# A change to a kernel

A Trainium2 kernel in Tile. Each change is traced through the code before it is run; then its result is given, and at the end why.

## The inputs

From the reference program:

~~~python
D_MODEL = 1024
BATCH = 1
SEQ = 256
DEPTH = 1
D_MIX = D_MODEL
D_POOL = D_MIX // 2
D_ATTN = D_MIX - D_POOL
POOL_WINDOWS = (2, 4, 8, 16)
N_POOL_GROUPS = len(POOL_WINDOWS)
POOL_GROUP_DIM = D_POOL // N_POOL_GROUPS
HEAD_DIM = 64
N_HEADS = D_ATTN // HEAD_DIM
DILATION_PAIRS = ((128, 1), (512, 4), (2048, 16))
Q_BLOCK = 128
D_PROJ_IN = D_POOL + 3 * D_ATTN
D_FF = 2816
N_MOD = 9
EPS = 1e-6
DEPTH_2 = 2
N_MIXERS = 2
N_HEADS_2 = D_MODEL // HEAD_DIM
MIX_WIDTH = N_HEADS_2 * HEAD_DIM
N_KV_A = max(1, N_HEADS_2 // 8)
N_KV_B = max(1, N_HEADS_2 // 4)
WINDOW = 128
MOBA_BLOCK = 256
MOBA_TOPK = 3
MOBA_Q_CHUNK = 16
ROPE_THETA = 10000.0
NORM_EPS = 1e-5
NEG = -1e30
N_LAYERS_A = (DEPTH_2 + 1) // 2
N_LAYERS_B = DEPTH_2 // 2
IN_A = 2 * MIX_WIDTH + 2 * N_KV_A * HEAD_DIM
IN_B = 2 * MIX_WIDTH + 2 * N_KV_B * HEAD_DIM
_drawn_inputs = setup_inputs
def setup_inputs(seed=0):
    out = dict(first_inputs(seed))
    for name, value in second_inputs(seed + 1).items():
        if name != "x":
            out[name + "_2"] = value
    return out
def setup_inputs(seed=0):
    import zlib
    import numpy as np
    out = dict(_drawn_inputs(seed))
    spreads = {}
    factors = {'b_ada': 2.69,
     'g_ffn1': 7.367,
     'g_mix': 4.872,
     'pool_scale': 5.284,
     'g_ffn2': 7.279,
     'norm_g_2': 8.0,
     'sinks_a_2': 5.317,
     'final_g_2': 2.943}
    for name, (base, spread) in spreads.items():
        noise = np.random.default_rng([zlib.crc32(name.encode()), seed]).standard_normal(out[name].shape)
        drawn = base * np.exp(spread * noise) if base else spread * noise
        out[name] = jnp.asarray(drawn.astype(out[name].dtype))
    for name, factor in factors.items():
        out[name] = (out[name] * factor).astype(out[name].dtype)
    return out
~~~

## The kernel

This version passes the check below.

~~~python
from contextlib import ExitStack
import concourse.bass as bass
import concourse.tile as tile
from concourse import mybir
from concourse._compat import with_exitstack
F32 = mybir.dt.float32
F32R = mybir.dt.float32r
AF = mybir.ActivationFunctionType
OP = mybir.AluOpType
AX = mybir.AxisListType
S = 256
D = 1024
NCH = 11
@with_exitstack
def tile_two_blocks(ctx: ExitStack, tc: tile.TileContext, a, out: bass.AP):
    nc = tc.nc
    pe, act, dve, pool, sp = nc.tensor, nc.scalar, nc.vector, nc.gpsimd, nc.sync
    const = ctx.enter_context(tc.tile_pool(name="const", bufs=1))
    resid = ctx.enter_context(tc.tile_pool(name="resid", bufs=1))
    wraw = ctx.enter_context(tc.tile_pool(name="wraw", bufs=5))
    whi = ctx.enter_context(tc.tile_pool(name="whi", bufs=8))
    wlo = ctx.enter_context(tc.tile_pool(name="wlo", bufs=8))
    p4 = ctx.enter_context(tc.tile_pool(name="p4", bufs=12))
    p2 = ctx.enter_context(tc.tile_pool(name="p2", bufs=24))
    gtp = ctx.enter_context(tc.tile_pool(name="gtp", bufs=2))
    small = ctx.enter_context(tc.tile_pool(name="small", bufs=32))
    ps_mm = ctx.enter_context(tc.tile_pool(name="ps_mm", bufs=4, space=bass.MemoryType.PSUM))
    ps_tp = ctx.enter_context(tc.tile_pool(name="ps_tp", bufs=2, space=bass.MemoryType.PSUM))
    ps_sc = ctx.enter_context(tc.tile_pool(name="ps_sc", bufs=2, space=bass.MemoryType.PSUM))
    def b4(shape, dt=F32):
        return p4.tile(shape, dt, tag="b4", name="b4")
    def b2(shape, dt=F32):
        return p2.tile(shape, dt, tag="b2", name="b2")
    def sm(n):
        return small.tile([128, 16], F32, tag="sm", name="sm")[:, :n]
    def psum_mm():
        return ps_mm.tile([128, 512], F32, tag="mm", name="mm")
    def psum_tp():
        return ps_tp.tile([128, 4, 128], F32, tag="tp", name="tp")
    def psum_sc():
        return ps_sc.tile([128, 512], F32, tag="sc", name="sc")
    def cload(shape, src, name):
        t = const.tile(shape, F32, name=name)
        sp.dma_start(t, src)
        return t
    def row_bcast(src_row, n):
        return bass.AP(tensor=src_row.tensor, offset=src_row.offset, ap=[[0, 128], [1, n]])
    flip = [0]
    def evac(out, in_):
        flip[0] ^= 1
        if flip[0]:
            act.activation(out=out, in_=in_, func=AF.Copy)
        else:
            dve.tensor_copy(out, in_)
    def wload(src):
        raw = wraw.tile([128, 1024], F32, tag="raw", name="raw")
        sp.dma_start(raw, src)
        hi = whi.tile([128, 1024], F32R, tag="hi", name="hi")
        act.activation(out=hi, in_=raw, func=AF.Copy)
        lo = wlo.tile([128, 1024], F32R, tag="lo", name="lo")
        dve.tensor_tensor(out=lo, in0=raw, in1=hi.bitcast(F32), op=OP.subtract)
        return hi, lo
    def mm3(o, xh, xl, wh, wl, start, stop):
        pe.matmul(o, lhsT=xh, rhs=wh, start=start, stop=False)
        pe.matmul(o, lhsT=xh, rhs=wl, start=False, stop=False)
        pe.matmul(o, lhsT=xl, rhs=wh, start=False, stop=stop)
    h = [resid.tile([128, D], F32, name=f"h{t}") for t in range(2)]
    cT = cload([128, 8], a["c"], "cT")
    sp.dma_start(h[0], a["x"][0:128])
    sp.dma_start(h[1], a["x"][128:256])
    ident = cload([128, 128], a["ident"], "ident")
    bcol = cload([128, 3, 2, 8], a["b_col"], "bcol")
    gcol = cload([128, 5, 8], a["g_col"], "gcol")
    neg_half = const.tile([128, 1], F32, name="neg_half")
    pool.memset(neg_half, -0.5)
    ones = const.tile([128, 128], F32, name="ones")
    pool.memset(ones, 1.0)
    cs = const.tile([128, 8], F32, name="cs")
    act.activation(out=cs, in_=cT, func=AF.Silu)
    late = {}
    def load_late():
        late["rope"] = cload([128, 2, 3, 32], a["rope"], "rope")
        late["mask"] = cload([128, 2, 256], a["mask"], "mask")
        late["pscale"] = cload([128, 4], a["pool_scale"], "pscale")
        sk = const.tile([128, 16], F32, name="sinks")
        sp.dma_start(sk, row_bcast(a["sinks"], 16))
        late["sinks"] = sk
    def ada_units(chunk):
        acc = b4([128, 1024])
        for k in range(8):
            raw = wraw.tile([128, 1024], F32, tag="raw", name="raw")
            sp.dma_start(raw, a["w_ada"][chunk, k])
            if k == 0:
                dve.tensor_scalar(acc, raw, cs[:, 0:1], None, op0=OP.mult)
            else:
                dve.scalar_tensor_tensor(
                    out=acc, in0=raw, scalar=cs[:, k:k + 1], in1=acc, op0=OP.mult, op1=OP.add
                )
            if k < 7:
                yield None
        yield acc
    def ada_cols(acc):
        o = small.tile([128, 16], F32, tag="sm", name="sm")
        for hf in range(2):
            tp = psum_tp()
            for j in range(4):
                pe.transpose(tp[:, j, :], acc[:, hf * 512 + j * 128: hf * 512 + (j + 1) * 128], ident)
            dve.tensor_reduce(out=o[:, hf * 4:hf * 4 + 4], in_=tp, op=OP.add, axis=AX.X)
        return o[:, 0:8]
    A = [const.tile([128, 8], F32, name=f"A{i}") for i in range(3)]
    SH = [const.tile([128, 8], F32, name=f"SH{i}") for i in range(3)]
    GT = {}
    def fin_sh(i, acc):
        dve.tensor_tensor(out=SH[i], in0=ada_cols(acc), in1=bcol[:, i, 0], op=OP.add)
    def fin_sc(i, acc):
        t = sm(8)
        dve.tensor_tensor(out=t, in0=ada_cols(acc), in1=bcol[:, i, 1], op=OP.add)
        dve.scalar_tensor_tensor(out=A[i], in0=t, scalar=1.0, in1=gcol[:, i], op0=OP.add, op1=OP.mult)
    def fin_gt(i, acc):
        f = 1.0 if i == 1 else 0.5
        br = b4([128, 1024])
        sp.dma_start(br, row_bcast(a["b_ada"][3 * i + 2], 1024))
        g = gtp.tile([128, 1024], F32, tag="gt", name="gt")
        for hf in range(2):
            sl = slice(hf * 512, hf * 512 + 512)
            ps = psum_sc()
            pe.matmul(ps, lhsT=ones, rhs=acc[:, sl], start=True, stop=True)
            dve.tensor_tensor(out=g[:, sl], in0=br[:, sl], in1=ps, op=OP.add)
            if f != 1.0:
                dve.tensor_scalar(g[:, sl], g[:, sl], f, None, op0=OP.mult)
        GT[i] = g
    def ada_task(kind, i):
        chunk = 3 * i + {"sh": 0, "sc": 1, "gt": 2}[kind]
        for acc in ada_units(chunk):
            if acc is not None:
                {"sh": fin_sh, "sc": fin_sc, "gt": fin_gt}[kind](i, acc)
            yield
    def chain(*tasks):
        for k, i in tasks:
            yield from ada_task(k, i)
    def rms(ss0, ss1, eps):
        v = sm(1)
        dve.scalar_tensor_tensor(out=v, in0=ss0, scalar=eps, in1=ss1, op0=OP.add, op1=OP.add)
        r = sm(1)
        pool.tensor_tensor(out=r, in0=v, in1=neg_half, op=OP.pow)
        return r
    def sumsq(src, hf):
        junk = b2([128, 512])
        ss = sm(1)
        act.activation(out=junk, in_=src[:, hf * 512:hf * 512 + 512], func=AF.Square,
                       scale=1.0 / 32.0, accum_out=ss)
        return ss
    def split_T(src, scale=None, shift=None):
        tp = psum_tp()
        for j in range(4):
            pe.transpose(tp[:, j, :], src[:, j * 128:(j + 1) * 128], ident)
        hi = b2([128, 4, 128], F32R)
        lo = b2([128, 4, 128], F32R)
        if scale is None:
            act.activation(out=hi, in_=tp, func=AF.Copy)
            dve.tensor_tensor(out=lo, in0=tp, in1=hi.bitcast(F32), op=OP.subtract)
            return hi, lo
        n = b2([128, 4, 128])
        for j in range(4):
            if shift is None:
                dve.tensor_scalar(n[:, j], tp[:, j], scale[:, j:j + 1], None, op0=OP.mult)
            else:
                dve.tensor_scalar(n[:, j], tp[:, j], scale[:, j:j + 1], shift[:, j:j + 1],
                                  op0=OP.mult, op1=OP.add)
        act.activation(out=hi, in_=n, func=AF.Copy)
        dve.tensor_tensor(out=lo, in0=n, in1=hi.bitcast(F32), op=OP.subtract)
        return hi, lo
    def norm_T(src, rstd, scale, shift):
        res = []
        for hf in range(2):
            xh = b2([128, 512])
            dve.tensor_scalar(xh, src[:, hf * 512:hf * 512 + 512], rstd, None, op0=OP.mult)
            res.append(split_T(xh, scale[:, hf * 4:hf * 4 + 4],
                               None if shift is None else shift[:, hf * 4:hf * 4 + 4]))
        return res
    def proj(nT, units, n):
        ps = psum_mm()
        kpu = 1024 // n
        for k in range(8):
            hi, lo = units[k // kpu]
            hi = hi.rearrange("p (k n) -> p k n", n=n)[:, k % kpu]
            lo = lo.rearrange("p (k n) -> p k n", n=n)[:, k % kpu]
            xh, xl = nT[k // 4]
            mm3(ps[:, :n], xh[:, k % 4], xl[:, k % 4], hi, lo, k == 0, k == 7)
        return ps[:, :n]
    def down(w, xT, nk, defer, epilogue, step=None):
        acc = [[psum_mm() for _ in range(2)] for _ in range(2)]
        def go(t, k, u):
            xh, xl = xT(t, k)
            hi, lo = u
            for x, w_, st, sp_ in ((xh, hi, k == 0, False), (xh, lo, False, False),
                                   (xl, hi, False, k == nk - 1)):
                for hf in range(2):
                    pe.matmul(acc[t][hf], lhsT=x, rhs=w_[:, hf * 512:hf * 512 + 512],
                              start=st, stop=sp_)
        for k in range(nk - defer):
            u = wload(w[k])
            for t in range(2):
                go(t, k, u)
            if step is not None:
                step(k)
        us = [wload(w[k]) for k in range(nk - defer, nk)]
        for t in range(2):
            for k in range(nk - defer, nk):
                go(t, k, us[k - nk + defer])
            epilogue(t, acc[t])
    def residual(t, acc, gate):
        ss = []
        for hf in range(2):
            sl = slice(hf * 512, hf * 512 + 512)
            if gate is not None:
                tmp = b2([128, 512])
                dve.tensor_tensor(out=tmp, in0=gate[:, sl], in1=acc[hf], op=OP.mult)
                dve.tensor_tensor(out=h[t][:, sl], in0=h[t][:, sl], in1=tmp, op=OP.add)
            else:
                dve.tensor_tensor(out=h[t][:, sl], in0=h[t][:, sl], in1=acc[hf], op=OP.add)
            ss.append(sumsq(h[t], hf))
        return ss
    def ffn(nT, wgu, wdn, epilogue, side, per_chunk):
        hT = []
        for c in range(NCH):
            us = [wload(wgu[c, u]) for u in range(4)]
            hc = (b2([128, 2, 256], F32R), b2([128, 2, 256], F32R)) if False else b4([128, 2, 2, 256], F32R)
            hT.append(hc)
            for t in range(2):
                ps = proj(nT[t], us, 512)
                s = small_row.tile([128, 256], F32, tag="silu", name="silu")
                act.activation(out=s, in_=ps[:, 0:256], func=AF.Silu)
                f = small_row.tile([128, 256], F32, tag="ff", name="ff")
                dve.tensor_tensor(out=f, in0=s, in1=ps[:, 256:512], op=OP.mult)
                tp = psum_tp()
                for j in range(2):
                    pe.transpose(tp[:, j, :], f[:, j * 128:(j + 1) * 128], ident)
                sl = slice(t * 128, t * 128 + 128)
                act.activation(out=hc[:, 0, :, sl], in_=tp[:, 0:2], func=AF.Copy)
                dve.tensor_tensor(out=hc[:, 1, :, sl], in0=tp[:, 0:2],
                                  in1=hc[:, 0, :, sl].bitcast(F32), op=OP.subtract)
            for _ in range(per_chunk):
                next(side, None)
        def xT(t, k):
            sl = slice(t * 128, t * 128 + 128)
            return hT[k // 2][:, 0, k % 2, sl], hT[k // 2][:, 1, k % 2, sl]
        for _ in side:
            pass
        down(wdn, xT, 22, 6, epilogue)
    small_row = ctx.enter_context(tc.tile_pool(name="small_row", bufs=2))
    def rope_apply(ps, nh, t):
        n = nh * 64
        cos = late["rope"][:, t, 0].unsqueeze(1).unsqueeze(1).to_broadcast([128, nh, 2, 32])
        v = ps.rearrange("p (h e i) -> p h e i", h=nh, e=2)
        t1 = b2([128, 512])[:, :n].rearrange("p (h e i) -> p h e i", h=nh, e=2)
        t2 = b2([128, 512])[:, :n].rearrange("p (h e i) -> p h e i", h=nh, e=2)
        dve.tensor_tensor(out=t1, in0=v, in1=cos, op=OP.mult)
        for e in range(2):
            sn = late["rope"][:, t, 1 + e].unsqueeze(1).to_broadcast([128, nh, 32])
            dve.tensor_tensor(out=t2[:, :, e], in0=v[:, :, 1 - e], in1=sn, op=OP.mult)
        dve.tensor_tensor(out=t1, in0=t1, in1=t2, op=OP.add)
        return t1.rearrange("p h e i -> p (h e i)")
    def q_prep(ps, t, rope):
        src = rope_apply(ps, 8, t) if rope else ps
        v = src.rearrange("p (h d) -> p h d", h=8)
        hl = b4([128, 8, 2, 64], F32R)
        act.activation(out=hl[:, :, 0], in_=v, func=AF.Copy)
        dve.tensor_tensor(out=hl[:, :, 1], in0=v, in1=hl[:, :, 0].bitcast(F32), op=OP.subtract)
        qT = b4([128, 8, 128], F32R)
        for g in range(2):
            tp = psum_tp()
            for j in range(4):
                pe.transpose(tp[:, j, :],
                             hl[:, g * 4 + j].rearrange("p a d -> p (a d)").bitcast(F32), ident)
            evac(qT[:, g * 4:g * 4 + 4], tp)
        return qT
    def k_prep(ps, nk, t, rope, kT):
        src = rope_apply(ps, nk, t) if rope else ps
        v = src.rearrange("p (h d) -> p h d", h=nk)
        for g in range((nk + 3) // 4):
            m = min(4, nk)
            vb = v[:, g * 4:g * 4 + m].unsqueeze(2).to_broadcast([128, m, 2, 64])
            kh = b2([128, 4, 2, 64], F32R)[:, :m]
            kl = b2([128, 4, 2, 64], F32R)[:, :m]
            act.activation(out=kh, in_=vb, func=AF.Copy)
            dve.tensor_tensor(out=kl, in0=vb, in1=kh.bitcast(F32), op=OP.subtract)
            for part, kk in enumerate((kh, kl)):
                tp = psum_tp()
                for j in range(m):
                    pe.transpose(tp[:, j, :], kk[:, j].rearrange("p a d -> p (a d)").bitcast(F32), ident)
                evac(kT[g][part][:, :m, t * 128:t * 128 + 128], tp[:, :m])
    def attn_batch(kind, t, qT, h0, i0, nh, grp, kT, v, o):
        nk = 128 * (t + 1)
        nb = t + 1
        ps = psum_sc().rearrange("p (h k) -> p h k", k=nk)
        for i in range(nh):
            kv = (h0 + i0 + i) // grp
            for part in range(2):
                pe.matmul(ps[:, i], lhsT=qT[:, i0 + i], rhs=kT[kv // 4][part][:, kv % 4, 0:nk],
                          start=part == 0, stop=part == 1)
        s = b2([128, 512]).rearrange("p (h k) -> p h k", k=nk)
        if kind == "dil":
            bias = late["dil"][(h0 + i0) // 4][:, (h0 + i0) % 4:(h0 + i0) % 4 + nh, 256 - nk:]
        else:
            bias = late["mask"][:, 0 if kind == "slide" else 1, 256 - nk:].unsqueeze(1).to_broadcast(
                [128, nh, nk])
        dve.tensor_tensor(out=s, in0=ps, in1=bias, op=OP.add)
        mx = sm(nh)
        dve.tensor_reduce(out=mx, in_=s, op=OP.max, axis=AX.X)
        nm = sm(nh)
        sk = late["sinks"][:, h0 + i0:h0 + i0 + nh]
        if kind == "slide":
            dve.scalar_tensor_tensor(out=mx, in0=mx, scalar=0.125, in1=sk, op0=OP.mult, op1=OP.max)
            dve.tensor_scalar(nm, mx, -1.0, None, op0=OP.mult)
        else:
            dve.tensor_scalar(nm, mx, -0.125, None, op0=OP.mult)
        den = sm(nh)
        for i in range(nh):
            act.activation(out=s[:, i], in_=s[:, i], func=AF.Exp, bias=nm[:, i:i + 1], scale=0.125,
                           accum_out=den[:, i:i + 1])
        if kind == "slide":
            es = sm(nh)
            dve.tensor_tensor(out=es, in0=sk, in1=nm, op=OP.add)
            act.activation(out=es, in_=es, func=AF.Exp)
            dve.tensor_tensor(out=den, in0=den, in1=es, op=OP.add)
        rd = sm(nh)
        dve.reciprocal(out=rd, in_=den)
        tp = psum_tp()
        for i in range(nh):
            for b in range(nb):
                pe.transpose(tp[:, i * nb + b, :], s[:, i, b * 128:(b + 1) * 128], ident)
        pT = b2([128, 4, 128])
        evac(pT, tp)
        po = psum_sc()[:, :nh * 64].rearrange("p (h d) -> p h d", d=64)
        for i in range(nh):
            kv = (h0 + i0 + i) // grp
            for b in range(nb):
                pe.matmul(po[:, i], lhsT=pT[:, i * nb + b], rhs=v[b][:, kv * 64:kv * 64 + 64],
                          start=b == 0, stop=b == nb - 1)
        dve.tensor_tensor(out=o[:, i0:i0 + nh], in0=po,
                          in1=rd.unsqueeze(2).to_broadcast([128, nh, 64]), op=OP.mult)
    def attn(kind, t, qT, h0, grp, kT, v):
        o = b2([128, 8, 64])
        nh = 4 // (t + 1)
        for i0 in range(0, 8, nh):
            attn_batch(kind, t, qT, h0, i0, nh, grp, kT, v, o)
        return o
    def mixer(nT, epilogue, side):
        load_late()
        late["dil"] = []
        kT = [(b4([128, 4, 256], F32R), b4([128, 4, 256], F32R)) for _ in range(2)]
        qT, v, u = [None, None], [None, None], [None, None]
        def chunk(c):
            us = [wload(a["w_in"][c, i]) for i in range(4)]
            for t in range(2):
                yield t, proj(nT[t], us, 512)
                next(side, None)
        for t, ps in chunk(0):
            k_prep(ps, 8, t, False, kT)
        for t, ps in chunk(1):
            qT[t] = q_prep(ps, t, False)
        for g in range(2):
            d = b4([128, 4, 256])
            sp.dma_start(d, a["dil"][g])
            late["dil"].append(d)
        for t, ps in chunk(2):
            v[t] = b2([128, 512])
            evac(v[t], ps)
        o = [attn("dil", t, qT[t], 0, 1, kT, v) for t in range(2)]
        for t, ps in chunk(3):
            u[t] = b2([128, 512])
            evac(u[t], ps)
        wp = b2([128, 4, 128])
        sp.dma_start(wp, a["w_pool"])
        pm = [b4([128, 4, 256]), b2([128, 4, 128])]
        sp.dma_start(pm[0], a["pm0"])
        sp.dma_start(pm[1], a["pm1"])
        yT = b4([128, 4, 256])
        yh = b4([128, 4, 256], F32R)
        yl = b4([128, 4, 256], F32R)
        for g in range(4):
            ps = psum_sc()[:, 0:256]
            pe.matmul(ps, lhsT=u[0][:, g * 128:(g + 1) * 128], rhs=pm[0][:, g], start=True, stop=False)
            pe.matmul(ps[:, 128:], lhsT=u[1][:, g * 128:(g + 1) * 128], rhs=pm[1][:, g],
                      start=False, stop=True)
            pooled = b2([128, 256])
            evac(pooled, ps)
            ps2 = psum_sc()[:, 0:256]
            pe.matmul(ps2, lhsT=wp[:, g], rhs=pooled, start=True, stop=True)
            dve.tensor_scalar(yT[:, g], ps2, late["pscale"][:, g:g + 1], None, op0=OP.mult)
        act.activation(out=yh, in_=yT, func=AF.Copy)
        dve.tensor_tensor(out=yl, in0=yT, in1=yh.bitcast(F32), op=OP.subtract)
        oT = [split_T(o[t].rearrange("p h d -> p (h d)")) for t in range(2)]
        def xT(t, k):
            if k < 4:
                sl = slice(t * 128, t * 128 + 128)
                return yh[:, k, sl], yl[:, k, sl]
            return oT[t][0][:, k - 4], oT[t][1][:, k - 4]
        for _ in side:
            pass
        down(a["w_out"], xT, 8, 6, epilogue)
    def layer(kind, nT, win, nkv, wout, epilogue):
        grp = 16 // nkv
        kT = [(b4([128, 4, 256], F32R), b4([128, 4, 256], F32R))]
        v = [None, None]
        qT = {}
        oT = {}
        def chunk(c, n):
            us = [wload(win[c][i]) for i in range(n * 8 // 1024)]
            for t in range(2):
                yield t, proj(nT[t], us, n)
        for t, ps in chunk(0, nkv * 128):
            k_prep(ps[:, :nkv * 64], nkv, t, True, kT)
            v[t] = b2([128, 512])
            evac(v[t][:, :nkv * 64], ps[:, nkv * 64:])
        for c in range(2):
            for t, ps in chunk(1 + c, 512):
                qT[c, t] = q_prep(ps, t, True)
        o = {}
        gz = {}
        def zc(c):
            for t, ps in chunk(3 + c, 512):
                e = b2([128, 512])
                act.activation(out=e, in_=ps, func=AF.Exp, scale=-1.0)
                dve.tensor_scalar(e, e, 1.0, None, op0=OP.add)
                dve.reciprocal(out=e, in_=e)
                dve.tensor_tensor(out=e, in0=e, in1=ps, op=OP.mult)
                gz[c, t] = e
        def heads(c):
            for t in range(2):
                o[c, t] = attn(kind, t, qT[c, t], 8 * c, grp, kT, v)
        heads(0)
        zc(0)
        heads(1)
        zc(1)
        for t in range(2):
            for c in range(2):
                ov = o[c, t].rearrange("p h d -> p (h d)")
                dve.tensor_tensor(out=ov, in0=ov, in1=gz[c, t], op=OP.mult)
                oT[c, t] = split_T(ov)
        def xT(t, k):
            hi, lo = oT[k // 4, t]
            return hi[:, k % 4], lo[:, k % 4]
        down(wout, xT, 8, 6, epilogue)
    side0 = chain(("sc", 0), ("sh", 0))
    for _ in side0:
        pass
    nT = {}
    for t in range(2):
        ss = [sumsq(h[t], hf) for hf in range(2)]
        nT[t] = norm_T(h[t], rms(ss[0], ss[1], 1e-6), A[0], SH[0])
    def mod_epilogue(i):
        def ep(t, acc):
            ss = residual(t, acc, GT[i])
            if i < 2:
                nT[t] = norm_T(h[t], rms(ss[0], ss[1], 1e-6), A[i + 1], SH[i + 1])
            else:
                r = rms(ss[0], ss[1], 1e-6)
                for hf in range(2):
                    sl = slice(hf * 512, hf * 512 + 512)
                    dve.scalar_tensor_tensor(out=h[t][:, sl], in0=h[t][:, sl], scalar=r,
                                             in1=late["gfin"][:, sl], op0=OP.mult, op1=OP.mult)
                s2 = [sumsq(h[t], hf) for hf in range(2)]
                nT[t] = norm_T(h[t], rms(s2[0], s2[1], 1e-5), gcol[:, 3], None)
        return ep
    ffn(dict(nT), a["w1_gu"], a["w1_down"], mod_epilogue(0),
        chain(("gt", 0), ("sc", 1), ("sh", 1), ("gt", 1)), 3)
    mixer(dict(nT), mod_epilogue(1), chain(("sc", 2), ("sh", 2)))
    late["gfin"] = gtp.tile([128, 1024], F32, tag="gt", name="gfin")
    sp.dma_start(late["gfin"], row_bcast(a["g_final"], 1024))
    ffn(dict(nT), a["w2_gu"], a["w2_down"], mod_epilogue(2), chain(("gt", 2)), 1)
    def ep_a(t, acc):
        ss = residual(t, acc, None)
        nT[t] = norm_T(h[t], rms(ss[0], ss[1], 1e-5), gcol[:, 4], None)
    layer("slide", dict(nT), a["w_in_a"], 2, a["w_out2"][0], ep_a)
    fg = gtp.tile([128, 1024], F32, tag="gt", name="fg")
    sp.dma_start(fg, row_bcast(a["final_g"], 1024))
    def ep_b(t, acc):
        ss = residual(t, acc, None)
        r = rms(ss[0], ss[1], 1e-5)
        for hf in range(2):
            sl = slice(hf * 512, hf * 512 + 512)
            o = b2([128, 512])
            dve.scalar_tensor_tensor(out=o, in0=h[t][:, sl], scalar=r, in1=fg[:, sl],
                                     op0=OP.mult, op1=OP.mult)
            sp.dma_start(out[t * 128:t * 128 + 128, sl], o)
    layer("moba", dict(nT), a["w_in_b"], 4, a["w_out2"][1], ep_b)
def _layouts(i):
    import numpy as np
    def C(x):
        return np.ascontiguousarray(x)
    def units(w):
        n = w.shape[1]
        r = 1024 // n
        return C(w.reshape(8 // r, r, 128, n).transpose(0, 2, 1, 3).reshape(8 // r, 128, 1024))
    def gate_up(g, u):
        g = g.reshape(4, 2, 128, NCH, 256)
        u = u.reshape(4, 2, 128, NCH, 256)
        w = np.stack([g, u], axis=4)
        return C(w.transpose(3, 0, 2, 1, 4, 5).reshape(NCH, 4, 128, 1024))
    d = {}
    d["x"] = C(i["x"].reshape(256, 1024))
    d["c"] = C(i["c"].reshape(8, 128).T)
    d["w_ada"] = C(i["w_ada"].reshape(8, 128, 9, 1024).transpose(2, 0, 1, 3))
    b = i["b_ada"].reshape(9, 1024)
    d["b_ada"] = C(b)
    d["b_col"] = C(b.reshape(3, 3, 8, 128)[:, 0:2].transpose(3, 0, 1, 2))
    g = np.stack([i["g_ffn1"].reshape(-1), i["g_mix"].reshape(-1), i["g_ffn2"].reshape(-1),
                  i["norm_g_2"][0], i["norm_g_2"][1]])
    d["g_col"] = C(g.reshape(5, 8, 128).transpose(2, 0, 1))
    d["w1_gu"] = gate_up(i["w1_gate"][0], i["w1_up"][0])
    d["w1_down"] = C(i["w1_down"].reshape(22, 128, 1024))
    d["w2_gu"] = gate_up(i["w2_gate"][0], i["w2_up"][0])
    d["w2_down"] = C(i["w2_down"].reshape(22, 128, 1024))
    w = i["w_in"][0]
    d["w_in"] = C(np.stack([units(w[:, o:o + 512]) for o in (1024, 512, 1536, 0)]))
    d["w_pool"] = C(i["w_pool"][0].transpose(1, 0, 2))
    d["pool_scale"] = C(i["pool_scale"].reshape(4, 128).T)
    d["w_out"] = C(i["w_out"].reshape(8, 128, 1024))
    w = i["w_in_a_2"][0]
    d["w_in_a0"] = units(w[:, 1024:1280])
    d["w_in_a1"] = C(np.stack([units(w[:, o:o + 512]) for o in (0, 512, 1280, 1792)]))
    w = i["w_in_b_2"][0]
    d["w_in_b0"] = units(w[:, 1024:1536])
    d["w_in_b1"] = C(np.stack([units(w[:, o:o + 512]) for o in (0, 512, 1536, 2048)]))
    d["w_out2"] = C(i["w_out_2"].reshape(2, 8, 128, 1024))
    d["sinks"] = C(i["sinks_a_2"].reshape(1, 16))
    d["g_final"] = C(i["g_final"].reshape(1, 1024))
    d["final_g"] = C(i["final_g_2"].reshape(1, 1024))
    return d
def _constants():
    import numpy as np
    f = np.float32
    d = {"ident": np.eye(128, dtype=f)}
    pos = np.arange(256, dtype=f)
    inv = np.power(f(10000.0), -np.arange(0, 64, 2, dtype=f) / f(64)).astype(f)
    ang = pos[:, None] * inv[None, :]
    cos, sin = np.cos(ang).astype(f), np.sin(ang).astype(f)
    r = np.stack([cos, -sin, sin], axis=1).reshape(2, 128, 3, 32)
    d["rope"] = np.ascontiguousarray(r.transpose(1, 0, 2, 3))
    q = np.arange(128)[:, None] + 128
    s = np.arange(256)[None, :]
    delta = q - s
    m = np.zeros((128, 2, 256), f)
    m[:, 0][(delta < 0) | (delta >= 128)] = -1e30
    m[:, 1][delta < 0] = -1e30
    d["mask"] = m
    mult = (delta <= 128).astype(np.int64) + (delta % 4 == 0) + (delta % 16 == 0)
    ok = (delta >= 0) & (mult > 0)
    lm = np.log(np.maximum(mult, 1).astype(np.float64))
    dil = np.full((8, 128, 256), -1e30, f)
    for hd in range(8):
        slope = 2.0 ** (-(hd + 1))
        dil[hd][ok] = (8.0 * (lm - slope * delta))[ok].astype(f)
    d["dil"] = np.ascontiguousarray(dil.reshape(2, 4, 128, 256).transpose(0, 2, 1, 3))
    pm = np.zeros((4, 256, 256), np.float64)
    for g, w in enumerate((2, 4, 8, 16)):
        for t in range(256):
            lo = max(0, t - w + 1)
            pm[g, lo:t + 1, t] = 1.0 / min(t + 1, w)
            pm[g, t, t] -= 1.0
    pm = pm.astype(f)
    d["pm0"] = np.ascontiguousarray(pm[:, :128, :].transpose(1, 0, 2))
    d["pm1"] = np.ascontiguousarray(pm[:, 128:, 128:].transpose(1, 0, 2))
    return d
def kernel(**inputs):
    import numpy as _np
    import concourse.bacc as _bacc
    import concourse.tile as _tile
    from concourse import mybir as _mybir
    from concourse.bass_utils import run_bass_kernel_spmd as _run
    arrays = _layouts({k: _np.asarray(v) for k, v in inputs.items()})
    arrays.update(_constants())
    nc = _bacc.Bacc("TRN2", target_bir_lowering=False, num_devices=1)
    ap = {}
    for k, v in arrays.items():
        ap[k] = nc.dram_tensor(f"in_{k}_dram", v.shape, _mybir.dt.from_np(v.dtype), kind="ExternalInput").ap()
    for n in "ab":
        a0, a1 = ap[f"w_in_{n}0"], ap[f"w_in_{n}1"]
        ap[f"w_in_{n}"] = [a0] + [a1[j] for j in range(4)]
    out = nc.dram_tensor("out_0_dram", (1, 256, 1024), _mybir.dt.float32, kind="ExternalOutput").ap()
    with _tile.TileContext(nc) as tc:
        tile_two_blocks(tc, ap, out[0])
    r = _run(nc, [{f"in_{k}_dram": v for k, v in arrays.items()}], core_ids=[0])
    return r.results[0]["out_0_dram"]
~~~

## The check

Each version is built for the chip and then run in the instruction-level simulator with its race detector on. The run must end, and the outputs must be finite and agree with the reference within bounds. A version can fail by a data race, a semaphore race, a deadlock, NaN or inf, wrong values, a read of memory that it has not written, or a refusal by the build. The simulator fills memory that was never written with NaN and refuses most reads of bytes that still belong to an earlier tile. Tile gives a tile its slot at its first write; tiles of one tag take their slots in the order in which the code first writes them, while other ready work may be reordered; a deadlock over slots is found when the kernel is built.

## Change 1, to the kernel above

~~~diff
--- before.py
+++ after.py
@@ -21,7 +21,7 @@
     whi = ctx.enter_context(tc.tile_pool(name="whi", bufs=8))
     wlo = ctx.enter_context(tc.tile_pool(name="wlo", bufs=8))
     p4 = ctx.enter_context(tc.tile_pool(name="p4", bufs=12))
-    p2 = ctx.enter_context(tc.tile_pool(name="p2", bufs=24))
+    p2 = ctx.enter_context(tc.tile_pool(name="p2", bufs=23))
     gtp = ctx.enter_context(tc.tile_pool(name="gtp", bufs=2))
     small = ctx.enter_context(tc.tile_pool(name="small", bufs=32))
     ps_mm = ctx.enter_context(tc.tile_pool(name="ps_mm", bufs=4, space=bass.MemoryType.PSUM))
@@ -77,14 +77,23 @@
     pool.memset(ones, 1.0)
     cs = const.tile([128, 8], F32, name="cs")
     act.activation(out=cs, in_=cT, func=AF.Silu)
+    cs32 = const.tile([128, 8, 32], F32, name="cs32")
+    dve.tensor_copy(cs32, cs.unsqueeze(2).to_broadcast([128, 8, 32]))
+    sel = const.tile([128, 1], F32, name="sel")
+    pool.memset(sel, 0.0)
+    for g in range(4):
+        pool.memset(sel[32 * g:32 * g + 1], 1.0)
+    identR = const.tile([128, 128], F32R, name="identR")
+    dve.tensor_copy(identR, ident)
     late = {}
     def load_late():
-        late["rope"] = cload([128, 2, 3, 32], a["rope"], "rope")
+        late["rope"] = cload([128, 2, 2, 3, 32], a["rope"], "rope")
         late["mask"] = cload([128, 2, 256], a["mask"], "mask")
         late["pscale"] = cload([128, 4], a["pool_scale"], "pscale")
         sk = const.tile([128, 16], F32, name="sinks")
         sp.dma_start(sk, row_bcast(a["sinks"], 16))
-        late["sinks"] = sk
+        dve.tensor_scalar(sk, sk, -1.0, None, op0=OP.mult)
+        late["nsinks"] = sk
     def ada_units(chunk):
         acc = b4([128, 1024])
         for k in range(8):
@@ -221,25 +230,82 @@
                 dve.tensor_tensor(out=h[t][:, sl], in0=h[t][:, sl], in1=acc[hf], op=OP.add)
             ss.append(sumsq(h[t], hf))
         return ss
-    def ffn(nT, wgu, wdn, epilogue, side, per_chunk):
+    def swiglu(ps, hc, t):
+        s = small_row.tile([128, 256], F32, tag="silu", name="silu")
+        act.activation(out=s, in_=ps[:, 0:256], func=AF.Silu)
+        f = small_row.tile([128, 256], F32, tag="ff", name="ff")
+        dve.tensor_tensor(out=f, in0=s, in1=ps[:, 256:512], op=OP.mult)
+        tp = psum_tp()
+        for j in range(2):
+            pe.transpose(tp[:, j, :], f[:, j * 128:(j + 1) * 128], ident)
+        sl = slice(t * 128, t * 128 + 128)
+        act.activation(out=hc[:, 0, :, sl], in_=tp[:, 0:2], func=AF.Copy)
+        dve.tensor_tensor(out=hc[:, 1, :, sl], in0=tp[:, 0:2],
+                          in1=hc[:, 0, :, sl].bitcast(F32), op=OP.subtract)
+    def new_hc():
+        return b4([128, 2, 2, 256], F32R)
+    def start():
+        xT = [b4([128, 4, 256]) for _ in range(2)]
+        for t in range(2):
+            ss = [sumsq(h[t], hf) for hf in range(2)]
+            r = rms(ss[0], ss[1], 1e-6)
+            for hf in range(2):
+                xh = b2([128, 512])
+                dve.tensor_scalar(xh, h[t][:, hf * 512:hf * 512 + 512], r, None, op0=OP.mult)
+                tp = psum_tp()
+                for j in range(4):
+                    pe.transpose(tp[:, j, :], xh[:, j * 128:(j + 1) * 128], ident)
+                act.activation(out=xT[hf][:, :, t * 128:t * 128 + 128], in_=tp, func=AF.Copy)
+        nh = [b4([128, 4, 256], F32R) for _ in range(2)]
+        nl = [b4([128, 4, 256], F32R) for _ in range(2)]
+        acc = [[psum_mm() for _ in range(2)], [psum_mm() for _ in range(2)], [psum_sc() for _ in range(2)]]
+        wc = None
+        for k in range(8):
+            pa = psum_tp().rearrange("p a b -> p (a b)")
+            for u in range(2):
+                raw = wraw.tile([128, 1024], F32, tag="raw", name="raw")
+                sp.dma_start(raw, a["w_ada1"][k, u])
+                for j in range(4):
+                    pe.matmul(pa[32 * j:32 * j + 32, 0:256], lhsT=cs32[:, u * 4 + j],
+                              rhs=raw[:, j * 256:j * 256 + 256], start=u == 0, stop=u == 1)
+            row = small_row.tile([128, 256], F32, tag="silu", name="row")
+            act.activation(out=row, in_=pa[:, 0:256], func=AF.Copy)
+            pc = psum_tp().rearrange("p a b -> p (a b)")
+            for j in range(2):
+                pe.matmul(pc[:, j:j + 1], lhsT=row[:, j * 128:j * 128 + 128], rhs=sel, start=True, stop=True)
+            dve.scalar_tensor_tensor(out=A[0][:, k:k + 1], in0=pc[:, 0:1], scalar=b1[:, k:k + 1],
+                                     in1=gcol[:, 0, k:k + 1], op0=OP.add, op1=OP.mult)
+            dve.tensor_tensor(out=SH[0][:, k:k + 1], in0=pc[:, 1:2], in1=bcol[:, 0, 0, k:k + 1], op=OP.add)
+            n = small_row.tile([128, 256], F32, tag="ff", name="n")
+            dve.tensor_scalar(n, xT[k // 4][:, k % 4], A[0][:, k:k + 1], SH[0][:, k:k + 1],
+                              op0=OP.mult, op1=OP.add)
+            xh, xl = nh[k // 4][:, k % 4], nl[k // 4][:, k % 4]
+            act.activation(out=xh, in_=n, func=AF.Copy)
+            dve.tensor_tensor(out=xl, in0=n, in1=xh.bitcast(F32), op=OP.subtract)
+            wab = wload(a["w1_start"][k])
+            if k % 2 == 0:
+                wc = wload(a["w1_gu"][2, k // 2])
+            for c in range(3):
+                hi, lo = [x[:, c * 512:c * 512 + 512] for x in wab] if c < 2 else \
+                    [x[:, (k % 2) * 512:(k % 2) * 512 + 512] for x in wc]
+                for t in range(2):
+                    sl = slice(t * 128, t * 128 + 128)
+                    mm3(acc[c][t], xh[:, sl], xl[:, sl], hi, lo, k == 0, k == 7)
         hT = []
-        for c in range(NCH):
+        for c in range(3):
+            hT.append(new_hc())
+            for t in range(2):
+                swiglu(acc[c][t], hT[c], t)
+        return [[(nh[i][:, :, t * 128:t * 128 + 128], nl[i][:, :, t * 128:t * 128 + 128])
+                 for i in range(2)] for t in range(2)], hT
+    def ffn(nT, wgu, wdn, epilogue, side, per_chunk, hT=()):
+        hT = list(hT)
+        for c in range(len(hT), NCH):
             us = [wload(wgu[c, u]) for u in range(4)]
-            hc = (b2([128, 2, 256], F32R), b2([128, 2, 256], F32R)) if False else b4([128, 2, 2, 256], F32R)
+            hc = new_hc()
             hT.append(hc)
             for t in range(2):
-                ps = proj(nT[t], us, 512)
-                s = small_row.tile([128, 256], F32, tag="silu", name="silu")
-                act.activation(out=s, in_=ps[:, 0:256], func=AF.Silu)
-                f = small_row.tile([128, 256], F32, tag="ff", name="ff")
-                dve.tensor_tensor(out=f, in0=s, in1=ps[:, 256:512], op=OP.mult)
-                tp = psum_tp()
-                for j in range(2):
-                    pe.transpose(tp[:, j, :], f[:, j * 128:(j + 1) * 128], ident)
-                sl = slice(t * 128, t * 128 + 128)
-                act.activation(out=hc[:, 0, :, sl], in_=tp[:, 0:2], func=AF.Copy)
-                dve.tensor_tensor(out=hc[:, 1, :, sl], in0=tp[:, 0:2],
-                                  in1=hc[:, 0, :, sl].bitcast(F32), op=OP.subtract)
+                swiglu(proj(nT[t], us, 512), hc, t)
             for _ in range(per_chunk):
                 next(side, None)
         def xT(t, k):
@@ -249,34 +315,39 @@
             pass
         down(wdn, xT, 22, 6, epilogue)
     small_row = ctx.enter_context(tc.tile_pool(name="small_row", bufs=2))
-    def rope_apply(ps, nh, t):
+    def rope_apply(ps, nh, t, w):
         n = nh * 64
-        cos = late["rope"][:, t, 0].unsqueeze(1).unsqueeze(1).to_broadcast([128, nh, 2, 32])
+        cos = late["rope"][:, w, t, 0].unsqueeze(1).unsqueeze(1).to_broadcast([128, nh, 2, 32])
         v = ps.rearrange("p (h e i) -> p h e i", h=nh, e=2)
         t1 = b2([128, 512])[:, :n].rearrange("p (h e i) -> p h e i", h=nh, e=2)
         t2 = b2([128, 512])[:, :n].rearrange("p (h e i) -> p h e i", h=nh, e=2)
         dve.tensor_tensor(out=t1, in0=v, in1=cos, op=OP.mult)
         for e in range(2):
-            sn = late["rope"][:, t, 1 + e].unsqueeze(1).to_broadcast([128, nh, 32])
+            sn = late["rope"][:, w, t, 1 + e].unsqueeze(1).to_broadcast([128, nh, 32])
             dve.tensor_tensor(out=t2[:, :, e], in0=v[:, :, 1 - e], in1=sn, op=OP.mult)
         dve.tensor_tensor(out=t1, in0=t1, in1=t2, op=OP.add)
         return t1.rearrange("p h e i -> p (h e i)")
     def q_prep(ps, t, rope):
-        src = rope_apply(ps, 8, t) if rope else ps
+        src = rope_apply(ps, 8, t, 0) if rope else ps
         v = src.rearrange("p (h d) -> p h d", h=8)
         hl = b4([128, 8, 2, 64], F32R)
-        act.activation(out=hl[:, :, 0], in_=v, func=AF.Copy)
-        dve.tensor_tensor(out=hl[:, :, 1], in0=v, in1=hl[:, :, 0].bitcast(F32), op=OP.subtract)
+        if rope:
+            act.activation(out=hl[:, :, 0], in_=v, func=AF.Copy)
+            dve.tensor_tensor(out=hl[:, :, 1], in0=v, in1=hl[:, :, 0].bitcast(F32), op=OP.subtract)
+        else:
+            act.activation(out=hl[:, :, 0], in_=v, func=AF.Copy, scale=-0.125)
+            dve.scalar_tensor_tensor(out=hl[:, :, 1], in0=v, scalar=-0.125,
+                                     in1=hl[:, :, 0].bitcast(F32), op0=OP.mult, op1=OP.subtract)
         qT = b4([128, 8, 128], F32R)
         for g in range(2):
             tp = psum_tp()
             for j in range(4):
-                pe.transpose(tp[:, j, :],
-                             hl[:, g * 4 + j].rearrange("p a d -> p (a d)").bitcast(F32), ident)
+                pe.transpose(tp.bitcast(F32R)[:, j, :],
+                             hl[:, g * 4 + j].rearrange("p a d -> p (a d)"), identR)
             evac(qT[:, g * 4:g * 4 + 4], tp)
         return qT
     def k_prep(ps, nk, t, rope, kT):
-        src = rope_apply(ps, nk, t) if rope else ps
+        src = rope_apply(ps, nk, t, 1) if rope else ps
         v = src.rearrange("p (h d) -> p h d", h=nk)
         for g in range((nk + 3) // 4):
             m = min(4, nk)
@@ -288,40 +359,39 @@
             for part, kk in enumerate((kh, kl)):
                 tp = psum_tp()
                 for j in range(m):
-                    pe.transpose(tp[:, j, :], kk[:, j].rearrange("p a d -> p (a d)").bitcast(F32), ident)
+                    pe.transpose(tp.bitcast(F32R)[:, j, :], kk[:, j].rearrange("p a d -> p (a d)"), identR)
                 evac(kT[g][part][:, :m, t * 128:t * 128 + 128], tp[:, :m])
     def attn_batch(kind, t, qT, h0, i0, nh, grp, kT, v, o):
         nk = 128 * (t + 1)
         nb = t + 1
-        ps = psum_sc().rearrange("p (h k) -> p h k", k=nk)
+        s = b2([128, 512]).rearrange("p (h k) -> p h k", k=nk)
+        nm = sm(nh)
+        den = sm(nh)
+        nsk = late["nsinks"][:, h0 + i0:h0 + i0 + nh]
+        for i1 in range(0, nh, 2):
+            ps = psum_sc().rearrange("p (h k) -> p h k", k=256)
+            for i in range(2):
+                hd = h0 + i0 + i1 + i
+                kv = hd // grp
+                for part in range(2):
+                    pe.matmul(ps[:, i], lhsT=qT[:, i0 + i1 + i], rhs=kT[kv // 4][part][:, kv % 4],
+                              start=part == 0, stop=part == 1)
+            for i in range(i1, i1 + 2):
+                hd = h0 + i0 + i
+                if kind == "dil":
+                    bias = late["dil"][hd // 4][:, hd % 4, 256 - nk:]
+                else:
+                    bias = late["mask"][:, 0 if kind == "slide" else 1, 256 - nk:]
+                dve.tensor_tensor_reduce(
+                    out=s[:, i], in0=ps[:, i - i1, 0:nk], in1=bias, scale=1.0,
+                    scalar=nsk[:, i:i + 1] if kind == "slide" else 3e38,
+                    op0=OP.add, op1=OP.min, accum_out=nm[:, i:i + 1])
         for i in range(nh):
-            kv = (h0 + i0 + i) // grp
-            for part in range(2):
-                pe.matmul(ps[:, i], lhsT=qT[:, i0 + i], rhs=kT[kv // 4][part][:, kv % 4, 0:nk],
-                          start=part == 0, stop=part == 1)
-        s = b2([128, 512]).rearrange("p (h k) -> p h k", k=nk)
-        if kind == "dil":
-            bias = late["dil"][(h0 + i0) // 4][:, (h0 + i0) % 4:(h0 + i0) % 4 + nh, 256 - nk:]
-        else:
-            bias = late["mask"][:, 0 if kind == "slide" else 1, 256 - nk:].unsqueeze(1).to_broadcast(
-                [128, nh, nk])
-        dve.tensor_tensor(out=s, in0=ps, in1=bias, op=OP.add)
-        mx = sm(nh)
-        dve.tensor_reduce(out=mx, in_=s, op=OP.max, axis=AX.X)
-        nm = sm(nh)
-        sk = late["sinks"][:, h0 + i0:h0 + i0 + nh]
-        if kind == "slide":
-            dve.scalar_tensor_tensor(out=mx, in0=mx, scalar=0.125, in1=sk, op0=OP.mult, op1=OP.max)
-            dve.tensor_scalar(nm, mx, -1.0, None, op0=OP.mult)
-        else:
-            dve.tensor_scalar(nm, mx, -0.125, None, op0=OP.mult)
-        den = sm(nh)
-        for i in range(nh):
-            act.activation(out=s[:, i], in_=s[:, i], func=AF.Exp, bias=nm[:, i:i + 1], scale=0.125,
+            act.activation(out=s[:, i], in_=s[:, i], func=AF.Exp, bias=nm[:, i:i + 1], scale=-1.0,
                            accum_out=den[:, i:i + 1])
         if kind == "slide":
             es = sm(nh)
-            dve.tensor_tensor(out=es, in0=sk, in1=nm, op=OP.add)
+            dve.tensor_tensor(out=es, in0=nm, in1=nsk, op=OP.subtract)
             act.activation(out=es, in_=es, func=AF.Exp)
             dve.tensor_tensor(out=den, in0=den, in1=es, op=OP.add)
         rd = sm(nh)
@@ -332,7 +402,7 @@
                 pe.transpose(tp[:, i * nb + b, :], s[:, i, b * 128:(b + 1) * 128], ident)
         pT = b2([128, 4, 128])
         evac(pT, tp)
-        po = psum_sc()[:, :nh * 64].rearrange("p (h d) -> p h d", d=64)
+        po = psum_mm()[:, :nh * 64].rearrange("p (h d) -> p h d", d=64)
         for i in range(nh):
             kv = (h0 + i0 + i) // grp
             for b in range(nb):
@@ -422,10 +492,8 @@
         def zc(c):
             for t, ps in chunk(3 + c, 512):
                 e = b2([128, 512])
-                act.activation(out=e, in_=ps, func=AF.Exp, scale=-1.0)
-                dve.tensor_scalar(e, e, 1.0, None, op0=OP.add)
-                dve.reciprocal(out=e, in_=e)
-                dve.tensor_tensor(out=e, in0=e, in1=ps, op=OP.mult)
+                act.activation(out=e, in_=ps, func=AF.Tanh, scale=0.5)
+                dve.scalar_tensor_tensor(out=e, in0=e, scalar=1.0, in1=ps, op0=OP.add, op1=OP.mult)
                 gz[c, t] = e
         def heads(c):
             for t in range(2):
@@ -437,19 +505,16 @@
         for t in range(2):
             for c in range(2):
                 ov = o[c, t].rearrange("p h d -> p (h d)")
-                dve.tensor_tensor(out=ov, in0=ov, in1=gz[c, t], op=OP.mult)
+                dve.scalar_tensor_tensor(out=ov, in0=ov, scalar=0.5, in1=gz[c, t], op0=OP.mult, op1=OP.mult)
                 oT[c, t] = split_T(ov)
         def xT(t, k):
             hi, lo = oT[k // 4, t]
             return hi[:, k % 4], lo[:, k % 4]
         down(wout, xT, 8, 6, epilogue)
-    side0 = chain(("sc", 0), ("sh", 0))
-    for _ in side0:
-        pass
+    b1 = const.tile([128, 8], F32, name="b1")
+    dve.tensor_scalar(b1, bcol[:, 0, 1], 1.0, None, op0=OP.add)
+    n0, h0 = start()
     nT = {}
-    for t in range(2):
-        ss = [sumsq(h[t], hf) for hf in range(2)]
-        nT[t] = norm_T(h[t], rms(ss[0], ss[1], 1e-6), A[0], SH[0])
     def mod_epilogue(i):
         def ep(t, acc):
             ss = residual(t, acc, GT[i])
@@ -464,8 +529,8 @@
                 s2 = [sumsq(h[t], hf) for hf in range(2)]
                 nT[t] = norm_T(h[t], rms(s2[0], s2[1], 1e-5), gcol[:, 3], None)
         return ep
-    ffn(dict(nT), a["w1_gu"], a["w1_down"], mod_epilogue(0),
-        chain(("gt", 0), ("sc", 1), ("sh", 1), ("gt", 1)), 3)
+    ffn(n0, a["w1_gu"], a["w1_down"], mod_epilogue(0),
+        chain(("gt", 0), ("sc", 1), ("sh", 1), ("gt", 1)), 4, h0)
     mixer(dict(nT), mod_epilogue(1), chain(("sc", 2), ("sh", 2)))
     late["gfin"] = gtp.tile([128, 1024], F32, tag="gt", name="gfin")
     sp.dma_start(late["gfin"], row_bcast(a["g_final"], 1024))
@@ -503,6 +568,8 @@
     d["x"] = C(i["x"].reshape(256, 1024))
     d["c"] = C(i["c"].reshape(8, 128).T)
     d["w_ada"] = C(i["w_ada"].reshape(8, 128, 9, 1024).transpose(2, 0, 1, 3))
+    w = i["w_ada"].reshape(2, 4, 128, 9, 8, 128)[:, :, :, (1, 0)]
+    d["w_ada1"] = C(w.transpose(4, 0, 2, 1, 3, 5).reshape(8, 2, 128, 1024))
     b = i["b_ada"].reshape(9, 1024)
     d["b_ada"] = C(b)
     d["b_col"] = C(b.reshape(3, 3, 8, 128)[:, 0:2].transpose(3, 0, 1, 2))
@@ -510,6 +577,8 @@
                   i["norm_g_2"][0], i["norm_g_2"][1]])
     d["g_col"] = C(g.reshape(5, 8, 128).transpose(2, 0, 1))
     d["w1_gu"] = gate_up(i["w1_gate"][0], i["w1_up"][0])
+    g = np.concatenate([d["w1_gu"][c].reshape(4, 128, 2, 512).transpose(0, 2, 1, 3) for c in range(2)], axis=3)
+    d["w1_start"] = C(g.reshape(8, 128, 1024))
     d["w1_down"] = C(i["w1_down"].reshape(22, 128, 1024))
     d["w2_gu"] = gate_up(i["w2_gate"][0], i["w2_up"][0])
     d["w2_down"] = C(i["w2_down"].reshape(22, 128, 1024))
@@ -537,22 +606,22 @@
     inv = np.power(f(10000.0), -np.arange(0, 64, 2, dtype=f) / f(64)).astype(f)
     ang = pos[:, None] * inv[None, :]
     cos, sin = np.cos(ang).astype(f), np.sin(ang).astype(f)
-    r = np.stack([cos, -sin, sin], axis=1).reshape(2, 128, 3, 32)
-    d["rope"] = np.ascontiguousarray(r.transpose(1, 0, 2, 3))
+    r = np.stack([cos, -sin, sin], axis=1).reshape(2, 128, 3, 32).transpose(1, 0, 2, 3)
+    d["rope"] = np.ascontiguousarray(np.stack([r * f(-0.125), r], axis=1))
     q = np.arange(128)[:, None] + 128
     s = np.arange(256)[None, :]
     delta = q - s
     m = np.zeros((128, 2, 256), f)
-    m[:, 0][(delta < 0) | (delta >= 128)] = -1e30
-    m[:, 1][delta < 0] = -1e30
+    m[:, 0][(delta < 0) | (delta >= 128)] = 1e30
+    m[:, 1][delta < 0] = 1e30
     d["mask"] = m
     mult = (delta <= 128).astype(np.int64) + (delta % 4 == 0) + (delta % 16 == 0)
     ok = (delta >= 0) & (mult > 0)
     lm = np.log(np.maximum(mult, 1).astype(np.float64))
-    dil = np.full((8, 128, 256), -1e30, f)
+    dil = np.full((8, 128, 256), 1e30, f)
     for hd in range(8):
         slope = 2.0 ** (-(hd + 1))
-        dil[hd][ok] = (8.0 * (lm - slope * delta))[ok].astype(f)
+        dil[hd][ok] = (slope * delta - lm)[ok].astype(f)
     d["dil"] = np.ascontiguousarray(dil.reshape(2, 4, 128, 256).transpose(0, 2, 1, 3))
     pm = np.zeros((4, 256, 256), np.float64)
     for g, w in enumerate((2, 4, 8, 16)):
~~~

### Trace

1. Hunks in diff order.
 - `p2` goes from 24 to 23 slots of 2 KiB; `p4` stays at `bufs=12`.
 - New constants `cs32`, `sel`, `identR`; `rope` gains an axis; `nsinks` is the negated sinks.
 - `ffn` is split into `swiglu`, `new_hc` and `start`. `start` uses tags b4, raw, hi, lo, mm, sc, tp, silu, ff, and does ffn1 chunks 0..2.
 - `ffn` takes `hT`, begins at chunk `len(hT)`, and `per_chunk` becomes 4 for ffn1.
 - `rope_apply`, `q_prep` and `k_prep`: scaled rope for q, F32R transposes.
 - `attn_batch`: negated scores, `tensor_tensor_reduce`, 256-wide scores, `po` in tag mm.
 - `zc` and the gate: tanh form. Host: `w_ada1`, `w1_start`, signs of mask and dil.

2. Space. The new constants leave little room, so bytes per partition are added. Pools: raw 20480, hi 32768, lo 32768, b4 49152, b2 23*2048 = 47104, gt 8192, sm 2048, silu and ff 4096, resid 8192; sum 204800. Constants, small ones padded to 32: cT 32, ident 512, bcol 192, gcol 160, neg_half 32, ones 512, cs 32, cs32 1024, sel 32, identR 512, A and SH 192, rope 1536, mask 2048, pscale 32, sinks 64, b1 32; sum 6944. Space. It fits with about 1,100 bytes left.

3. Modulation in `start`. `w_ada1` reshapes to (u, j, p, c, k, col) and transposes to [k, u, p, j, c, col], with c = 0 the scale chunk and 1 the shift chunk. `cs32[:, u*4+j]` is the matching slice of c. `pa[32*j:32*j+32, 0:256]` writes quadrant j, opened by `start=u == 0` and closed by `stop=u == 1`. Could the four groups in one bank clear each other? The Trainium skill's PSUM page says that groups in different quadrants of a bank are independent, so they do not. `sel` has ones at partitions 0, 32, 64, 96, so `row` times `sel` adds one copy per quadrant. `A = (pc0 + b1)*g` with `b1 = b + 1` equals the old value. All 128 rows and 256 columns of `pa` are written before `act.activation(out=row, ...)`.

4. PSUM in `start`. `acc` holds four mm banks and two sc banks; `pa` and `pc` use the two tp banks. Eight banks in all, with tp released each trip. Nothing else in `start` asks for mm or sc, and swiglu drains them afterwards. This fits.

5. b4 tiles of `start`, in first-write order: xT0, xT1, nh0, nl0 (k = 0), nh1, nl1 (k = 4). That is six. Then hc0, hc1, hc2. xT is last read at k = 7, so it is released. nh and nl are returned as slices in `n0` and given to `ffn` as `nT`. `proj(nT[t], us, 512)` reads them in every chunk from 3 to 10, so these four slots stay held until the projection of chunk 10. Previously that operand came from `split_T`, in b2. Each hc stays held until `down`, since `xT` there reads `hT[k // 2]`.

6. Does the b4 demand fit twelve slots? The side chain uses 8 nexts a task and 4 nexts a chunk, so a task covers two chunks.
 - After `start`: 4 (nh, nl) + 3 (hc0..2) = 7.
 - Chunk 3: hc3 gives 8, acc of gt0 gives 9.
 - Chunk 4: hc4 gives 10, then `br` gives 11; both acc and br are released, leaving 9.
 - Chunk 5: hc5 gives 10, acc of sc1 gives 11.
 - Chunk 6: hc6 gives 12; `fin_sc` lets acc go, leaving 11.
 - Chunk 7: hc7 gives 12.
 - Next 17, still in chunk 7: acc of sh1 needs a thirteenth.

 All twelve are then nh0, nh1, nl0, nl1 and hc0..hc7.

7. Can one of the twelve be released without that acc? The hc tiles need `down`; nh and nl need only the projections of chunks 8, 9 and 10. Those projections do not read acc or hc, so they could run ahead if their own buffers allow. Mm, tp and ff hold some blocked chunks, so that alone does not settle it; the weights decide.

8. Weights and side loads share tag raw, `bufs=5`, first written in code order. Nexts 17..20 in chunk 7 load four `w_ada` raws. The reader of the first is `dve.tensor_scalar(acc, raw, ...)`, the first write of the slotless acc; the other three are read by `scalar_tensor_tensor` into the same acc, after it. Four raw slots are stuck. Chunk 8 then loads its four units through the fifth slot, since `wload` frees each raw once hi and lo are made (hi and lo have 8 slots). Next 21 follows in chunk 8 and loads the fifth `w_ada` raw, also read only into acc. All five raw slots are now stuck.

9. The `wload(wgu[9, 0])` of chunk 9 therefore cannot get a raw slot. The projections of chunks 9 and 10 wait on it, nh and nl wait on those projections, acc waits on nh and nl, and the five raws wait on acc. The cycle closes. Reordering of other ready work does not help: first writes within tag raw keep code order, and `down` loads its weights through the same tag, later. The old code escapes: no nh or nl in b4, so it holds at most 11 hc plus one acc, and the last `br` takes acc's slot after the two `ones` matmuls, which do not need br.

10. Attention. `ps` is [128, 2, 256]; for t = 0 the product covers all 256 keys, and both `k_prep` calls precede any attention, so kT is written. Only `0:nk` is read. With q scaled by -0.125, `op1=OP.min` from `-sink` or 3e38 gives minus the maximum, and `scale=-1.0` gives exp(score - max). Masks of +1e30 give 0. dil becomes `slope*delta - lm`, the old bias over 8 negated. The Trainium skill does not describe a pointer start value for this reduction; nothing printed shows a fault there.

11. Rope stacks to [p, w, t, 3, 32], matching `late["rope"][:, w, t, 0]`; w = 0 for q, 1 for k. The F32R transposes have input, identity and output of one dtype, and hi and lo are already F32R values. `zc` gives (tanh(x/2)+1)*x and the gate multiplies by 0.5, which is x*sigmoid(x). `w1_start` puts chunk 0 in columns 0..511 and chunk 1 in 512..1023, with k = 2u + r, as `start` reads. These close.

12. Weighing. The arithmetic and the space hold. The b4 shortage in ffn1 at chunk 7 is fixed by counts and tag order on every schedule, and the raw tag turns it into a closed cycle. The forecast is a slot deadlock, found when the kernel is built.

Verdict before the run: it deadlocks (chance of passing: 4 in 100).

### Result

The version deadlocked.

~~~text
DeadlockException: Deadlock detected!
Tile b4_1201 (needed by I-1204, InstTensorScalarPtr from kernel.py::103) is waiting for a slot of tag 'b4' (without tag= or offset=, a tile's tag is its name) of pool 'p4' (bufs=12); all of that tag's slots are held by b4_1011, b4_1132, b4_184, b4_185, b4_186, b4_187, b4_602, b4_621, b4_640, b4_683, b4_789, b4_905.
Tile raw_1310 (needed by I-1311, InstDMACopy from kernel.py::101) is waiting for a slot of tag 'raw' (without tag= or offset=, a tile's tag is its name) of pool 'wraw' (bufs=5); all of that tag's slots are held by raw_1202, raw_1205, raw_1208, raw_1211, raw_1307.
If the tiles on a line above must be live at the same time, raise bufs= for their tag or give some of them another tag.
  line 652, in kernel: with _tile.TileContext(nc) as tc:
~~~

## Trying a fix

Steps 6 to 9 found it: b4_1201 is the acc of sh1; b4_184 to b4_187 are nh and nl, the other eight b4 names hc0..hc7. The raw_1202, raw_1205, raw_1208, raw_1211 and raw_1307 tiles wait on that acc, raw_1310 is wload(wgu[9, 0]).

~~~diff
--- before.py
+++ after.py
@@ -195,6 +195,7 @@
             hi = hi.rearrange("p (k n) -> p k n", n=n)[:, k % kpu]
             lo = lo.rearrange("p (k n) -> p k n", n=n)[:, k % kpu]
-            xh, xl = nT[k // 4]
-            mm3(ps[:, :n], xh[:, k % 4], xl[:, k % 4], hi, lo, k == 0, k == 7)
+            kpt = 8 // len(nT)
+            xh, xl = nT[k // kpt]
+            mm3(ps[:, :n], xh[:, k % kpt], xl[:, k % kpt], hi, lo, k == 0, k == 7)
         return ps[:, :n]
     def down(w, xT, nk, defer, epilogue, step=None):
@@ -257,6 +258,6 @@
                     pe.transpose(tp[:, j, :], xh[:, j * 128:(j + 1) * 128], ident)
                 act.activation(out=xT[hf][:, :, t * 128:t * 128 + 128], in_=tp, func=AF.Copy)
-        nh = [b4([128, 4, 256], F32R) for _ in range(2)]
-        nl = [b4([128, 4, 256], F32R) for _ in range(2)]
+        nh = [b2([128, 2, 256], F32R) for _ in range(4)]
+        nl = [b2([128, 2, 256], F32R) for _ in range(4)]
         acc = [[psum_mm() for _ in range(2)], [psum_mm() for _ in range(2)], [psum_sc() for _ in range(2)]]
         wc = None
@@ -280,5 +281,5 @@
             dve.tensor_scalar(n, xT[k // 4][:, k % 4], A[0][:, k:k + 1], SH[0][:, k:k + 1],
                               op0=OP.mult, op1=OP.add)
-            xh, xl = nh[k // 4][:, k % 4], nl[k // 4][:, k % 4]
+            xh, xl = nh[k // 2][:, k % 2], nl[k // 2][:, k % 2]
             act.activation(out=xh, in_=n, func=AF.Copy)
             dve.tensor_tensor(out=xl, in0=n, in1=xh.bitcast(F32), op=OP.subtract)
@@ -298,5 +299,5 @@
                 swiglu(acc[c][t], hT[c], t)
         return [[(nh[i][:, :, t * 128:t * 128 + 128], nl[i][:, :, t * 128:t * 128 + 128])
-                 for i in range(2)] for t in range(2)], hT
+                 for i in range(4)] for t in range(2)], hT
     def ffn(nT, wgu, wdn, epilogue, side, per_chunk, hT=()):
         hT = list(hT)
~~~

Eight b2 tiles of 2048 bytes now hold nh and nl, as split_T once did, so b4 peaks at 11 hc plus one acc, and the last br follows that acc. Space is unchanged. The eight fit the 23 b2 slots beside short-lived tiles, and proj indexes four pairs or two by len(nT). What remains is a fault the deadlock hid, in the new reduction, the F32R transposes or the quadrant groups, since nothing has been simulated yet. Chance of passing: 85 in 100.

The patched version passed the check.

The pass confirms that moving `nh` and `nl` out of b4 breaks the cycle; the patched version was not run on a chip. The patch cures the fault and keeps the whole change; its price is eight b2 slots held to chunk 10. In the cause, "raw_1310 is wload(wgu[9, 0])" is false: I-1311 at `kernel.py::101`, two lines above the `tensor_scalar`, is a `w_ada` load, next 22 in chunk 8. `xT` needs no move.

## Why change 1 failed

The stated check gives the deciding rules: a tile takes its slot at its first write, and first writes within one tag keep code order. Neither lets a later chunk's weight load pass a side load that waits for a raw slot. Before the change `split_T` kept the normalised operand in b2, so the projections of ffn1 held no b4 slot from chunk to chunk beyond the hc tiles.

On a chip. The build stops while the instructions are being ordered, so no program exists and nothing reaches a chip.

The trace in hindsight. The forecast was right. Steps 6 to 9 decided it, and the twelve holders in the message match step 6's list. Step 1's list of the tags that `start` uses leaves out b2 and sm. Step 9 holds: `wload(wgu[9, 0])` gets no slot, since it stands behind the `w_ada` load of chunk 8 that the message names. The space sum recounts to 211744, leaving about 1,100 bytes. The patched version leaves the `tensor_tensor_reduce` with a pointer start and the F32R transposes as the change wrote them, so its pass settles step 10's open doubt and step 11 for the simulator.

To carry over. When a long-lived operand moves into a tag that also holds accumulating results and side-task buffers, count that tag's live tiles at every loop trip, and check whether the loads stuck behind the missing slot share a tag with the loads that would free it.
